# A change to a kernel

A Trainium2 kernel in Tile for eight cores. Each change is traced through the code before it is run; then its result is given, and at the end why.

## The inputs

From the reference program:

~~~python
D_MODEL = 1024
BATCH = 1
SEQ = 512
DEPTH = 1
SSD_EXPAND = 2
D_INNER = SSD_EXPAND * D_MODEL
SSD_HEAD_DIM = 64
SSD_HEADS = D_INNER // SSD_HEAD_DIM
SSD_GROUPS = 8
SSD_STATE = 128
SSD_CONV = 5
SSD_CHUNK = 128
CONV_DIM = D_INNER + 2 * SSD_GROUPS * SSD_STATE
ATTN_HEAD_DIM = 64
ATTN_Q_HEADS = D_MODEL // ATTN_HEAD_DIM
ATTN_KV_HEADS = 4
ATTN_WIDTH = ATTN_Q_HEADS * ATTN_HEAD_DIM
KV_WIDTH = ATTN_KV_HEADS * ATTN_HEAD_DIM
WINDOW = 128
BLOCK = 128
N_BUCKETS = 32
MAX_DISTANCE = 128
D_FF = 4 * D_MODEL
EPS = 1e-6
IN_SPLITS = (D_INNER, CONV_DIM, 2 * SSD_HEADS, ATTN_WIDTH, KV_WIDTH, KV_WIDTH, 2 * D_MODEL)
N_IN = sum(IN_SPLITS)
kernel_name = 'hybrid_ssd_swa_encoder'
_drawn_inputs = setup_float32
def setup_float32(seed: int = 0) -> dict:
    key = jax.random.key(0)
    ks = jax.random.split(key, 24)
    f32 = jnp.float32
    nrm = lambda k, shape, s: jax.random.normal(k, shape, f32) * s
    gain = lambda k, shape: 1.0 + 0.05 * jax.random.normal(k, shape, f32)
    dt0 = jnp.exp(jax.random.uniform(ks[10], (DEPTH, 2, SSD_HEADS), f32, math.log(1e-3), math.log(1e-1)))
    return {
        'x': jax.random.normal(ks[0], (BATCH, SEQ, D_MODEL), f32),
        'pre_mix_norm': gain(ks[1], (DEPTH, D_MODEL)),
        'w_in': nrm(ks[2], (DEPTH, D_MODEL, N_IN), D_MODEL ** -0.5),
        'b_gate': nrm(ks[3], (DEPTH, 2 * D_MODEL), 0.1),
        'conv_w': nrm(ks[4], (DEPTH, SSD_CONV, 1, CONV_DIM), SSD_CONV ** -0.5),
        'conv_b': nrm(ks[5], (DEPTH, CONV_DIM), 0.02),
        'dt_bias': dt0 + jnp.log(-jnp.expm1(-dt0)),
        'a_log': jnp.log(jax.random.uniform(ks[6], (DEPTH, 2, SSD_HEADS), f32, 1.0, 16.0)),
        'd_skip': gain(ks[7], (DEPTH, SSD_HEADS)),
        'ssd_norm': gain(ks[8], (DEPTH, D_INNER)),
        'w_ssd_out': nrm(ks[9], (DEPTH, D_INNER, D_MODEL), D_INNER ** -0.5),
        'attn_sink': nrm(ks[11], (DEPTH, ATTN_Q_HEADS), 0.5),
        'rel_bias_table': nrm(ks[12], (N_BUCKETS, ATTN_Q_HEADS), 0.5),
        'w_attn_out': nrm(ks[13], (DEPTH, ATTN_WIDTH, D_MODEL), ATTN_WIDTH ** -0.5),
        'w_o': nrm(ks[14], (DEPTH, D_MODEL, D_MODEL), D_MODEL ** -0.5),
        'post_mix_norm': gain(ks[15], (DEPTH, D_MODEL)),
        'pre_mlp_norm': gain(ks[16], (DEPTH, D_MODEL)),
        'w_mlp_in': nrm(ks[17], (DEPTH, D_MODEL, D_FF), D_MODEL ** -0.5),
        'w_mlp_out': nrm(ks[18], (DEPTH, D_FF, D_MODEL), D_FF ** -0.5),
        'post_mlp_norm': gain(ks[19], (DEPTH, D_MODEL)),
    }
def setup_float32(seed=0):
    import zlib
    import numpy as np
    out = dict(_drawn_inputs(seed))
    spreads = {}
    factors = {'d_skip': 3.011, 'attn_sink': 8.0, 'conv_b': 2.76}
    for name, (base, spread) in spreads.items():
        noise = np.random.default_rng([zlib.crc32(name.encode()), seed]).standard_normal(out[name].shape)
        drawn = base * np.exp(spread * noise) if base else spread * noise
        out[name] = __import__('jax').numpy.asarray(drawn.astype(out[name].dtype))
    for name, factor in factors.items():
        out[name] = (out[name] * factor).astype(out[name].dtype)
    return out
def setup_inputs():
    return {k: jnp.asarray(v).astype(jnp.bfloat16) for k, v in setup_float32(0).items()}
~~~

## The kernel

This version passes the check below. Parts that the changes do not touch are left out, as marked.

~~~python
from concourse import mybir
import concourse.bass as bass
import numpy as np
import ml_dtypes
BF = mybir.dt.bfloat16
F32 = mybir.dt.float32
OP = mybir.AluOpType
AF = mybir.ActivationFunctionType
AX = mybir.AxisListType
ALL = ("core_a", "core_b", "hbm")
NEG = -1e30
EPS = 1e-6
# ... lines 13 to 23 left out
def _constants():
    i = np.arange(128)
    ident = np.eye(128)
# ... lines 27 to 32 left out
    for dh in range(8):
        sel[dh, dh, :] = 1.0
        sel[8 + dh, dh, :] = 1.0
    ind = np.zeros((8, 4, 128))
    for hl in range(2):
        for c in range(4):
            ind[hl * 4 + c, c, :] = 1.0
    hot = np.zeros((128, 512))
    for m in range(511):
        rel = m - 255
        n = abs(rel)
        if n > 128:
            hot[32, m] = NEG
        else:
            b = max(k for k in range(16) if BUCKET_START[k] <= n)
            hot[b + (16 if rel > 0 else 0), m] = 1.0
    bf = lambda a: np.ascontiguousarray(a).astype(ml_dtypes.bfloat16)
    return (bf(np.concatenate([ident, upper, lower, mask_f, mask_b], 1)), bf(sel[0:16].reshape(16, -1)),
            bf(ind.reshape(8, -1)), bf(hot[0:33]))
def kernel(tc, ins, outs):
    nc = tc.nc
    V, S, G, T = nc.vector, nc.scalar, nc.gpsimd, nc.tensor
    GROUP = [list(range(8))]
    pid = nc.partition_id()
    cdram, sdram, idram, hdram = (nc.inline_tensor(c, name="const%d" % i) for i, c in enumerate(_constants()))
    x = ins["x"][0]
    w_in = ins["w_in"][0].rearrange("(k p) c -> p k c", p=128)
    with tc.sbuf_pool(name="sb", bufs=1) as sb, \
            tc.sbuf_pool(name="wk", bufs=2) as wk, \
            tc.psum_pool(name="pm", bufs=3) as pm, \
            tc.psum_pool(name="pt", bufs=1) as pt, \
            tc.psum_pool(name="pa", bufs=2) as pa, \
            tc.tile_pool(name="dr", bufs=1, space=bass.MemoryType.DRAM) as dr:
        def mm(shape=(128, 512), dt=F32):
            return pm.tile(list(shape), dt, name="mm")
        tpt = pt.tile([128, 2, 512], BF, name="tpt")
        turn = [0]
        def tp(shape):
            turn[0] ^= 1
            n = int(np.prod(shape[1:]))
            v = tpt[0:shape[0], turn[0], 0:n]
            if len(shape) == 2:
                return v
            return v.rearrange("p (a b) -> p a b", a=shape[1])
        def at():
# ... lines 78 to 84 stand in the diff
        wps = at()[:, 0]
        for i in range(8):
            T.matmul(wps, warm[:, 0:128], warm[:], start=True, stop=True)
        xh = sb.tile([128, 2, 4, 1024], BF, name="xh", tag="a16")
        xt = xh[:, 0]
        for t in range(4):
            nc.sync.dma_start(out=xt[:, t, :], in_=x[t * 128:(t + 1) * 128, :])
        cst = sb.tile([128, 640], BF, name="cst")
        S.dma_start(out=cst[:, 0:128], in_=cdram[:, 0:128])
        S.preload_act_table_set("natural_log_exp_and_others")
        ident, upper, lower, mask_f, mask_b = (cst[:, 128 * n:128 * n + 128] for n in range(5))
        def rows(ap, k):
            return ap.rearrange("(k p) -> k p", k=k)
        g1r = sb.tile([8, 128], BF, name="g1r")
        S.dma_start(out=g1r[:], in_=rows(ins["pre_mix_norm"][0], 8))
        tab = sb.tile([64, 2], BF, name="tab")
        G.memset(tab[32:33, :], 1.0)
        S.dma_start(out=tab[0:32, :], in_=ins["rel_bias_table"][:, :])
        hot = sb.tile([33, 512], BF, name="hot")
        S.dma_start(out=hot[:], in_=hdram[:, :])
        small = sb.tile([128, 16], BF, name="small")
        m8 = sb.tile([128, 4, 8, 128], BF, name="m8", tag="m8")
        sel0, selb, wq = m8[:, 0], m8[:, 1], m8[:, 2]
        wkk = m8[:, 3].rearrange("p k (a f) -> p k a f", a=2)
        csr = sb.tile([128, 512], BF, name="csr", tag="csr")
        for t_ in (csr, sel0, selb):
            V.memset(t_[:] if t_ is csr else t_, 0.0)
        prow = sb.tile([32, 128], BF, name="prow")
        G.memset(prow[:], 0.0)
        cw = ins["conv_w"][0, :, 0, :]
        cb = ins["conv_b"][0]
        ch_off = [pid * 256, pid * 256 + 128, pid * 128 + 2048, pid * 128 + 3072]
        for t in range(4):
            G.dma_start(out=prow[5 * t:5 * t + 5, :], in_=cw[:, bass.ds(ch_off[t], 128)])
        G.dma_start(out=prow[20:22, :], in_=rows(cb[bass.ds(pid * 256, 256)], 2))
        G.dma_start(out=prow[22:24, :], in_=cb[2048:4096].rearrange("(h c) -> h c", h=2)[:, bass.ds(pid * 128, 128)])
        G.dma_start(out=prow[24:26, :], in_=rows(ins["ssd_norm"][0], 2))
        G.dma_start(out=prow[26:28, :], in_=rows(ins["b_gate"][0][bass.ds(pid * 256, 256)], 2))
        dsk = sb.tile([128, 4], BF, name="dsk")
        G.dma_start(out=dsk[:], in_=ins["d_skip"][0:1, :].broadcast_to([128, 4]))
        snk = sb.tile([128, 2], BF, name="snk")
        G.dma_start(out=snk[:], in_=ins["attn_sink"][0:1, :].broadcast_to([128, 2]))
        xo = sb.tile([64, 1024], BF, name="xo", tag="sq")
        G.dma_start(out=xo[:], in_=x[bass.ds(pid * 64, 64), :])
        prow2 = sb.tile([24, 128], BF, name="prow2")
        for n, nm in enumerate(("post_mix_norm", "pre_mlp_norm", "post_mlp_norm")):
            G.dma_start(out=prow2[8 * n:8 * n + 8, :], in_=rows(ins[nm][0], 8))
        wxz = sb.tile([128, 8, 512], BF, name="wxz", tag="wxz")
        wgb = sb.tile([128, 8, 512], BF, name="wgb", tag="wgb")
        wvd = sb.tile([128, 8, 72], BF, name="wvd")
        kvh = pid // 2
        def wload(out, col, n):
            nc.sync.dma_start(out=out, in_=w_in[:, :, bass.ds(col, n)])
        for d in range(2):
            wload(wvd[:, :, 64 + 4 * d:68 + 4 * d], pid * 4 + (W_DT + 32 * d), 4)
        wload(wvd[:, :, 0:64], kvh * 64 + W_V, 64)
        nc.sync.dma_start(out=small[:, 0:8].rearrange("p (d r) -> p d r", d=2), in_=ins["dt_bias"][0].unsqueeze(0).broadcast_to([128, 2, 4]))
        nc.sync.dma_start(out=small[:, 8:16].rearrange("p (d r) -> p d r", d=2), in_=ins["a_log"][0].unsqueeze(0).broadcast_to([128, 2, 4]))
        wload(wgb[:, :, 0:128], pid * 128 + W_B, 128)
        nc.sync.dma_start(out=cst[:, 128:], in_=cdram[:, 128:])
        wload(wgb[:, :, 128:256], pid * 128 + W_C, 128)
        for t_ in (sel0, selb):
            nc.sync.dma_start(out=t_[0:16].rearrange("p a b -> p (a b)"), in_=sdram[:, :])
        nc.sync.dma_start(out=csr[32:40, :], in_=idram[:, :])
        wload(wxz[:, :, 0:256], pid * 256 + W_X, 256)
        wload(wq, pid * 128 + W_Q, 128)
        wload(wkk[:, :, 0, :], kvh * 64 + W_K, 64)
        tabb = sb.tile([64, 2, 128], BF, name="tabb")
        V.tensor_copy(tabb[0:33], tab[0:33, :].unsqueeze(2).broadcast_to([33, 2, 128]))
        scr = dr.tile([2, 128, 512], BF, name="scr")
        vec = sb.tile([128, 2, 512], BF, name="vec", tag="v2")
        bias = sb.tile([128, 2, 386], BF, name="bias")
        def bulk(out, name, k0, c0=0, c1=1024):
            k = out.shape[1]
            return nc.sync.dma_start(out=out, in_=ins[name][0].rearrange("(k p) c -> p k c", p=128)[:, k0:k0 + k, c0:c1])
        def behind(inst, *after):
            for a_ in after:
                tc.add_manual_dep(inst.ins, a_.ins.name, mybir.DependencyInfo(mybir.DependencyClass.Sync, mybir.DependencyReason.DATA), reason="load after exchange")
        w1_home = ["w1a", "w1e", "cv", "m8", "hT", "wxz", "wgb", "Es"]
        w2_home = ["ecs", "hx", "wa0", "wa1", "ws0", "ws1", "ws2", "ws3"]
        w1, w2 = [], []
        def load_w1(i):
            w = sb.tile([128, 8, 512], BF, name="w1_%d" % i, tag=w1_home[i])
            i_ = bulk(w[:], "w_mlp_in", 0, 512 * i, 512 * i + 512)
            w1.append(w)
            return i_
        def load_w2(i):
            w = sb.tile([128, 4, 1024], BF, name="w2_%d" % i, tag=w2_home[i])
            i_ = bulk(w[:], "w_mlp_out", 4 * i)
            w2.append(w)
            return i_
        ones = sb.tile([128, 3, 128], BF, name="ones")
        for n, val in enumerate((1.0, 1.0 / 256, 1.0 / 1024)):
            G.memset(ones[:, n], val)
        ones1, ones256, ones1024 = (ones[:, n] for n in range(3))
        ss = sb.tile([128, 4], F32, name="ss")
        rs = sb.tile([128, 4], F32, name="rs")
# ... lines 182 to 213 stand in the diff
            flat = scr[a].flatten()
            nc.sync.dma_start(out=bias[:, a, 1:385],
                        in_=flat[127:127 + 128 * 511].rearrange("(p f) -> p f", f=511)[:, 0:384])
            V.tensor_copy(bias[:, a, 0:1], snk[:, a:a + 1])
            V.tensor_copy(bias[:, a, 385:386], snk[:, a:a + 1])
        wload(wgb[:, :, 256:512], pid * 256 + W_G, 256)
        wao = [sb.tile([128, 4, 1024], BF, name="wao%d" % i, tag="wa%d" % i) for i in range(2)]
        wso = [sb.tile([128, 4, 1024], BF, name="wso%d" % i, tag="ws%d" % i) for i in range(4)]
        for i in range(2):
            bulk(wao[i][:], "w_attn_out", 4 * i)
        for i in range(4):
            bulk(wso[i][:], "w_ssd_out", 4 * i)
        wo = sb.tile([128, 8, 1024], BF, name="wo", tag="a16")
# ... lines 227 to 277 stand in the diff
        V.scalar_tensor_tensor(out=dtv[:], in0=dtr[:], scalar=0.0, in1=dtl[:], op0=OP.max, op1=OP.add)
        ea = sm("ea", F32, (128, 8))
        S.activation(ea[:], small[:, 8:16], AF.Exp)
        av, ah, al = sm("av"), sm("ah", BF), sm("al", BF)
        V.scalar_tensor_tensor(out=av[:], in0=dtv[:], scalar=-1.0, in1=ea[:].unsqueeze(1).broadcast_to([128, 4, 8]), op0=OP.mult, op1=OP.mult)
        V.tensor_copy(ah[:], av[:])
        V.tensor_tensor(out=al[:], in0=av[:], in1=ah[:], op=OP.subtract)
# ... lines 285 to 290 stand in the diff
                T.matmul(csp[:, 0, :, 4 * d:4 * d + 4], tri, src[:, :, 4 * d:4 * d + 4], start=n == 0, stop=n == 1)
        for n, src in enumerate((ah, al)):
            T.matmul(csp[:, 1], ones1, src[:], start=n == 0, stop=n == 1)
        cs = sm("cs", F32, (128, 2, 4, 8))
        V.tensor_copy(cs[:], csp[:])
        cshl = sm("cshl", BF, (128, 4, 16))
        V.tensor_copy(cshl[:, :, 0:8], cs[:, 0])
        V.tensor_tensor(out=cshl[:, :, 8:16], in0=cs[:, 0], in1=cshl[:, :, 0:8], op=OP.subtract)
        sbias, bhl = sm("sbias"), sm("bhl", BF, (128, 8, 2, 4))
        V.tensor_tensor(out=sbias[:], in0=lndt[:], in1=cs[:, 0], op=OP.subtract)
        sbv = sbias[:].rearrange("p c d -> p d c")
        V.tensor_copy(bhl[:, :, 0], sbv)
        V.tensor_tensor(out=bhl[:, :, 1], in0=sbv, in1=bhl[:, :, 0], op=OP.subtract)
        wsum, wexp, dec = sm("wsum"), sm("wexp", BF), sm("dec")
# ... lines 305 to 326 stand in the diff
            d = dh // 4
            lo = 128 if d == 0 else 0
            e2 = at()
            ep, dp = e2[:, 0, 0:384], e2[:, 1]
            T.matmul(ep, sel0[:, dh, :], csr[:, lo:lo + 384], start=True, stop=True)
            S.activation(ecs[:, dh, :], ep, AF.Exp)
            T.matmul(dp, selb[:, dh, :], csr[:], start=True, stop=False)
            T.matmul(dp.rearrange("p (c l) -> p c l", c=4), ident,
                     (mask_f if d == 0 else mask_b).unsqueeze(1).broadcast_to([128, 4, 128]), start=False, stop=True)
# ... lines 336 to 391 stand in the diff
            lo = 129 if b == 0 else 0
            wd = nk * 128 + 1
            q0 = 0 if b == 0 else 1
            sp = at()
            for a in range(2):
                T.matmul(sp[:, a, 0:wd], ident, bias[:, a, lo:lo + wd], start=True, stop=False)
            for a in range(2):
                T.matmul(sp[:, a, q0:q0 + nk * 128], qT[64 * a:64 * a + 64, b * 128:(b + 1) * 128],
                         kT[64 * a:64 * a + 64, k0 * 128:(k1 + 1) * 128], start=False, stop=True)
            nm = wk.tile([128, 2], F32, name="nm")
            V.tensor_reduce(out=nm[:], in_=sp[:, :, 0:wd], axis=AX.X, op=OP.max, negate=True)
            p = wk.tile([128, 2, 385], BF, name="p")
            den = wk.tile([128, 2], F32, name="den")
# ... lines 405 to 452 stand in the diff
        for q in range(2):
            yp = mm()
            for c in range(4):
                for j in range(2):
                    r = 2 * q + j
                    terms = [(xtok[:, c, q, 64 * j:64 * j + 64], Ms[:, r, c * 128:(c + 1) * 128])]
                    if c > 0:
                        terms.append((hst[:, 0, c, 64 * r:64 * r + 64], cwt[:, r, (c - 1) * 128:c * 128]))
                    if c < 3:
                        terms.append((hst[:, 1, c, 64 * r:64 * r + 64], cwt[:, 4 + r, c * 128:(c + 1) * 128]))
                    for n, (l, rr) in enumerate(terms):
                        T.matmul(yp[64 * j:64 * j + 64, c * 128:(c + 1) * 128], l, rr, start=n == 0, stop=n == len(terms) - 1)
            u = wk.tile([128, 512], BF, name="u", tag="u")
            V.scalar_tensor_tensor(out=u[:], in0=xc[:, q, :], scalar=dskf[:, q:q + 1], in1=yp[:], op0=OP.mult, op1=OP.add)
            V.tensor_tensor(out=u2[:, q, :], in0=u[:], in1=zs[:, q, :], op=OP.mult)
            S.activation(sq[:, q, :], u2[:, q, :], AF.Square)
        vp = mm()
        for q in range(2):
            T.matmul(vp[:], ones256, sq[:, q, :], start=q == 0, stop=q == 1)
        yl = sb.tile([128, 512], F32, name="yl", tag="f1")
        yr = sb.tile([128, 512], BF, name="yr", tag="yr")
        S.activation(yl[:], vp[:], AF.Ln, bias=eps[:])
        S.activation(yr[:], yl[:], AF.Exp, scale=-0.5)
        sendY = sb.tile([128, 8, 2, 64], BF, name="sendY")
        for q in range(2):
            V.scalar_tensor_tensor(out=sendY[:, :, q, :], in0=u2[:, q, :].rearrange("p (s f) -> p s f", s=8),
                                   scalar=pf[:, NW + q:NW + q + 1], in1=yr[:].rearrange("p (s f) -> p s f", s=8),
                                   op0=OP.mult, op1=OP.mult)
        recvA = sb.tile([128, 8, 3, 64], BF, name="recvA")
        recvY = sb.tile([128, 8, 2, 64], BF, name="recvY")
        def a2a(dst, src):
            with tc.collective(replica_groups=GROUP, shared_outs=[dst], sems=1) as cc:
                (rsem,) = cc.sems
                inc = cc.remote_dma_broadcast_einops(dst, src, remote_sem=rsem, rearrange="R p S f -> S p R f")
                cc.wait_inc(rsem, inc, acquire=[dst])
        def fl(t):
            return t[:].rearrange("p s a f -> p s (a f)")
        a2a(fl(recvA), fl(sendA))
        a2a(fl(recvY), fl(sendY))
        xop = tp([128, 8, 64])
        for k in range(8):
            T.transpose(xop[:, k, :], xo[:, k * 128:(k + 1) * 128], ident[0:64, 0:64])
        xoT = sb.tile([128, 8, 64], BF, name="xoT")
        V.tensor_copy(xoT[:], xop[:])
        pat = mm((128, 8, 64))
        for j in range(8):
            for k in range(8):
                T.matmul(pat[:, j, :], wao[k // 4][:, k % 4, j * 128:(j + 1) * 128], recvA[:, k, 0, :], start=k == 0, stop=k == 7)
        pps2 = tp([128, 24])
        T.transpose(pps2[:], prow2[:], ident[0:24, 0:24])
        pg = sb.tile([128, 24], F32, name="pg")
        V.tensor_copy(pg[:], pps2[:])
        ga = sb.tile([128, 8, 64], F32, name="ga", tag="f0")
        V.scalar_tensor_tensor(out=ga[:].rearrange("p (r a) f -> p r (a f)", a=2), in0=recvA[:, 4:8, 1:3, :].rearrange("p r a f -> p r (a f)"), scalar=1.0,
                               in1=pat[:].rearrange("p (r a) f -> p r (a f)", a=2), op0=OP.add, op1=OP.mult)
        pss = mm((128, 8, 64))
        first = None
        for j in range(8):
            for k in range(16):
                m_ = T.matmul(pss[:, j, :], wso[k // 4][:, k % 4, j * 128:(j + 1) * 128], recvY[:, k // 2, k % 2, :], start=k == 0, stop=k == 15)
                first = m_ if (j, k) == (0, 0) else first
        behind(load_w1(7), first)
        for i in range(4):
            behind(load_w2(i), first)
        for i in range(4, 8):
            load_w2(i)
        gs = sb.tile([128, 8, 64], F32, name="gs", tag="f1")
        V.scalar_tensor_tensor(out=gs[:].rearrange("p (r a) f -> p r (a f)", a=2), in0=recvA[:, 0:4, 1:3, :].rearrange("p r a f -> p r (a f)"), scalar=1.0,
                               in1=pss[:].rearrange("p (r a) f -> p r (a f)", a=2), op0=OP.add, op1=OP.mult)
        mT = sb.tile([128, 8, 64], BF, name="mT", tag="cbs")
        V.tensor_tensor(out=mT[:], in0=gs[:], in1=ga[:], op=OP.add)
        pmx = mm((128, 8, 64))
        for j in range(8):
            for k in range(8):
                T.matmul(pmx[:, j, :], wo[:, k, j * 128:(j + 1) * 128], mT[:, k, :], start=k == 0, stop=k == 7)
        def gbc(off):
            return pg[:, off:off + 8].unsqueeze(2).broadcast_to([128, 8, 64])
        def rms(src, scale, name):
            q = sb.tile([128, 8, 64], BF, name=name + "q", tag="nq")
            S.activation(q[:], src, AF.Square, scale=scale)
            vps = mm((128, 64))
            for j in range(8):
                T.matmul(vps[:], ones1024, q[:, j, :], start=j == 0, stop=j == 7)
            l = sb.tile([128, 64], F32, name=name + "l")
            rr = sb.tile([128, 64], F32, name=name + "r")
            S.activation(l[:], vps[:], AF.Ln, bias=eps[:])
            S.activation(rr[:], l[:], AF.Exp, scale=-0.5)
            return rr[:].unsqueeze(1).broadcast_to([128, 8, 64])
        g2h = sb.tile([128, 8], F32, name="g2h")
        V.tensor_scalar(out=g2h[:], in0=pg[:, G2:G2 + 8], scalar1=0.5, scalar2=None, op0=OP.mult)
        r2 = rms(pmx[:], 0.5, "n2")
        t2 = sb.tile([128, 8, 64], F32, name="t2", tag="f0")
        V.tensor_tensor(out=t2[:], in0=pmx[:], in1=g2h[:].unsqueeze(2).broadcast_to([128, 8, 64]), op=OP.mult)
        V.tensor_tensor(out=t2[:], in0=t2[:], in1=r2, op=OP.mult)
        x2 = sb.tile([128, 8, 64], F32, name="x2", tag="x2")
        V.tensor_tensor(out=x2[:], in0=t2[:], in1=xoT[:], op=OP.add)
        r3 = rms(x2[:], 1.0, "n3")
        t3 = sb.tile([128, 8, 64], F32, name="t3", tag="f1")
        V.tensor_tensor(out=t3[:], in0=x2[:], in1=gbc(G3), op=OP.mult)
        h2 = sb.tile([128, 512], BF, name="h2", tag="yr")
        V.tensor_tensor(out=h2[:].rearrange("p (j f) -> p j f", j=8), in0=t3[:], in1=r3, op=OP.mult)
        h2v = h2[:].rearrange("p (j f) -> p j f", j=8)
        hid = sb.tile([128, 32, 64], BF, name="hid", tag="z4")
        for q in range(4):
            ps = mm((128, 8, 64))
            for f in range(8 * q, 8 * q + 8):
                for k in range(8):
                    T.matmul(ps[:, f % 8, :], w1[f // 4][:, k, (f % 4) * 128:(f % 4) * 128 + 128], h2v[:, k, :],
                             start=k == 0, stop=k == 7)
            rl = wk.tile([128, 8, 64], BF, name="rl", tag="u")
            S.activation(rl[:], ps[:], AF.Relu)
            V.tensor_tensor(out=hid[:, 8 * q:8 * q + 8, :], in0=rl[:], in1=rl[:], op=OP.mult)
        zt = sb.tile([1, 128], BF, name="zt")
        G.memset(zt[:], 0.0)
        pf2 = mm((128, 8, 64))
        T.matmul(pf2[:].rearrange("p a b -> p (a b)"), zt[:], hid[0:1, 0:8, :].rearrange("p a b -> p (a b)"), start=True, stop=False)
        for f in range(32):
            for j in range(8):
                T.matmul(pf2[:, j, :], w2[f // 4][:, f % 4, j * 128:(j + 1) * 128], hid[:, f, :], start=False, stop=f == 31 and j == 7)
        pfv = pf2[:]
        r4 = rms(pfv, 1.0, "n4")
        t4 = sb.tile([128, 8, 64], F32, name="t4", tag="f0")
        V.tensor_tensor(out=t4[:], in0=pfv, in1=gbc(G4), op=OP.mult)
        V.tensor_tensor(out=t4[:], in0=t4[:], in1=r4, op=OP.mult)
        o = sb.tile([128, 8, 64], BF, name="o", tag="csr")
        V.tensor_tensor(out=o[:], in0=t4[:], in1=x2[:], op=OP.add)
        op_ = tp([128, 4, 128])
        o2 = sb.tile([128, 4, 2, 64], BF, name="o2", tag="cbs")
        V.tensor_copy(o2[:], o[:].rearrange("p (b a) f -> p a b f", b=2))
        for a in range(4):
            T.transpose(op_[:, a, :], o2[:, a].rearrange("p b f -> p (b f)"), ident)
        ot = sb.tile([128, 512], BF, name="ot", tag="yr")
        V.tensor_copy(ot[:], op_[:].rearrange("p a b -> p (a b)"))
        oall = sb.tile([128, 8, 512], BF, name="oall", tag="wxz")
        with tc.collective(replica_groups=GROUP, shared_outs=[oall[:]], sems=1) as cc:
            (rsem,) = cc.sems
            inc = cc.remote_dma_broadcast_einops(oall[:], ot[:], remote_sem=rsem, repeat="R p f -> S p R f")
            cc.wait_inc(rsem, inc, acquire=[oall[:]])
        dst = outs[0][0].rearrange("(r t) (b f) -> b t r f", t=64, b=2)
        nc.sync.dma_start(out=dst[0], in_=oall[0:64])
        S.dma_start(out=dst[1], in_=oall[64:128])
        sched.__exit__(None, None, None)
~~~

## The check

Each version is built for the chip and then run in the instruction-level simulator with its race detector on. The run must end, and the outputs must be finite and agree with the reference within bounds. A version can fail by a data race, a semaphore race, a deadlock, NaN or inf, wrong values, a read of memory that it has not written, or a refusal by the build. The simulator fills memory that was never written with NaN and refuses most reads of bytes that still belong to an earlier tile. Tile gives a tile its slot at its first write; tiles of one tag take their slots in the order in which the code first writes them, while other ready work may be reordered; a deadlock over slots is found when the kernel is built.

## Change 1, to the kernel above

~~~diff
--- before.py
+++ after.py
@@ -78,7 +78,7 @@
             return pa.tile([128, 2, 512], F32, name="at")
         eps = sb.tile([128, 1], F32, name="eps")
         V.memset(eps[:], EPS)
-        sched = tc.manual_schedule(engines={mybir.EngineType.Activation})
+        sched = tc.manual_schedule(engines={mybir.EngineType.Activation, mybir.EngineType.PE})
         sched.__enter__()
         warm = sb.tile([128, 512], BF, name="warm", tag="sq")
         V.memset(warm[:], 0.0)
@@ -182,32 +182,39 @@
         lnv = sb.tile([128, 4], F32, name="lnv")
         hT = sb.tile([128, 8, 512], BF, name="hT", tag="hT")
         g1f = sb.tile([128, 8], F32, name="g1f")
-        with tc.high_priority():
+        junk = sb.tile([128, 2, 1024], BF, name="junk", tag="z4")
+        with tc.high_priority(), tc.manual_schedule(engines={mybir.EngineType.DVE}):
             hp = [mm((128, 2, 512), BF) for _ in range(3)] + [pa.tile([128, 2, 2, 512], BF, name="at")[:, 0]]
-            gps = tp([128, 8])
-            T.transpose(gps[:], g1r[:], ident[0:8, 0:8])
-            V.tensor_copy(g1f[:], gps[:])
+            def evac(k, h):
+                src, dst, g = hp[k // 2][:, k % 2, 256 * h:256 * h + 256], hT[:, k, 256 * h:256 * h + 256], g1f[:, k:k + 1]
+                if h == 1 and k in (1, 4, 7):
+                    S.activation(dst, src, AF.Copy, scale=g)
+                else:
+                    V.tensor_scalar(out=dst, in0=src, scalar1=g, scalar2=None, op0=OP.mult)
             for t in range(4):
+                S.activation(junk[:, t % 2], xt[:, t, :], AF.Square, accum_out=ss[:, t:t + 1])
+                S.activation(lnv[:, t:t + 1], ss[:, t:t + 1], AF.Ln, bias=eps[:], scale=1.0 / 1024)
+                S.activation(rs[:, t:t + 1], lnv[:, t:t + 1], AF.Exp, scale=-0.5)
+                V.tensor_scalar(out=xh[:, 1, t], in0=xt[:, t, :], scalar1=rs[:, t:t + 1], scalar2=None, op0=OP.mult)
+                if t == 2:
+                    for k in range(3):
+                        evac(k, 0)
+                if t == 3:
+                    for k in range(3, 8):
+                        evac(k, 0)
                 for k in range(8):
-                    T.transpose(hp[k // 2][:, k % 2, t * 128:(t + 1) * 128], xt[:, t, k * 128:(k + 1) * 128], ident)
+                    T.transpose(hp[k // 2][:, k % 2, t * 128:(t + 1) * 128], xh[:, 1, t, k * 128:(k + 1) * 128], ident)
+                if t == 0:
+                    gps = tp([128, 8])
+                    T.transpose(gps, g1r[:], ident[0:8, 0:8])
+                if t == 1:
+                    V.tensor_copy(g1f[:], gps)
             for k in range(8):
-                g = g1f[:, k:k + 1]
-                if k in (1, 4, 7):
-                    if k == 1:
-                        for t in range(4):
-                            S.activation(xh[:, 1, t], xt[:, t, :], AF.Square, accum_out=ss[:, t:t + 1])
-                    if k == 4:
-                        S.activation(lnv[:], ss[:], AF.Ln, bias=eps[:], scale=1.0 / 1024)
-                        S.activation(rs[:], lnv[:], AF.Exp, scale=-0.5)
-                    S.activation(hT[:, k, :], hp[k // 2][:, k % 2, :], AF.Copy, scale=g)
-                else:
-                    last_ev = V.tensor_scalar(out=hT[:, k, :], in0=hp[k // 2][:, k % 2, :], scalar1=g, scalar2=None, op0=OP.mult)
+                evac(k, 1)
         bp2 = at()
         for a in range(2):
-            bps = bp2[:, a]
-            T.matmul(bps, tabb[0:33, a, :], hot[:], start=True, stop=True)
-            with tc.issue_after(last_ev.ins):
-                V.tensor_copy(vec[:, a, :], bps)
+            T.matmul(bp2[:, a], tabb[0:33, a, :], hot[:], start=True, stop=True)
+            S.copy(vec[:, a, :], bp2[:, a])
             nc.sync.dma_start(out=scr[a], in_=vec[:, a, :])
         wload(wxz[:, :, 256:512], pid * 256, 256)
         for a in range(2):
@@ -227,51 +234,47 @@
         bulk(wo[:], "w_o", 0)
         load_w1(0)
         load_w1(1)
-        def proj(lhs):
-            ps = mm()
-            for k in range(8):
-                T.matmul(ps[:], lhs(k), hT[:, k, :], start=k == 0, stop=k == 7)
-            return ps
+        class Proj:
+            def __init__(self, lhs, done):
+                self.lhs, self.done, self.k = lhs, done, 0
+            def run(self, n=8):
+                if self.k == 0:
+                    self.ps = mm()
+                for _ in range(n):
+                    k = self.k
+                    T.matmul(self.ps[:], self.lhs(k), hT[:, k, :], start=k == 0, stop=k == 7)
+                    self.k += 1
+                if self.k == 8:
+                    self.done(self.ps)
         vps = mm((128, 4, 128))
         for t in range(4):
             for k in range(8):
-                last_v = T.matmul(vps[:, t, 0:72], hT[:, k, t * 128:(t + 1) * 128], wvd[:, k, :], start=k == 0, stop=k == 7)
-        rsh = sb.tile([128, 2, 4], BF, name="rsh")
-        V.tensor_copy(rsh[:, 0], rs[:])
-        V.tensor_tensor(out=rsh[:, 1], in0=rs[:], in1=rsh[:, 0], op=OP.subtract)
-        rbp = mm((128, 4, 128))
-        for t in range(4):
-            for n in range(2):
-                with tc.issue_after(last_v.ins):
-                    T.matmul(rbp[:, t, :], rsh[:, n, t:t + 1].broadcast_to([128, 128]), ident, start=n == 0, stop=n == 1)
-        rbc = sb.tile([128, 512], F32, name="rbc", tag="f0")
-        V.tensor_copy(rbc[:], rbp[:].rearrange("p a b -> p (a b)"))
-        vd = sb.tile([128, 4, 72], F32, name="vd")
-        V.tensor_tensor(out=vd[:], in0=vps[:, :, 0:72], in1=rs[:].unsqueeze(2).broadcast_to([128, 4, 72]), op=OP.mult)
+                T.matmul(vps[:, t, 0:72], hT[:, k, t * 128:(t + 1) * 128], wvd[:, k, :], start=k == 0, stop=k == 7)
         vt = sb.tile([128, 4, 64], BF, name="vt")
-        V.tensor_copy(vt[:], vd[:, :, 0:64])
-        pps = tp([128, 32])
-        with tc.issue_after(last_v.ins):
-            T.transpose(pps[:], prow[:], ident[0:32, 0:32])
-        pf = sb.tile([128, 32], F32, name="pf")
-        V.tensor_copy(pf[:], pps[:])
-        CW, CB_, NW, BG, G2, G3, G4 = 0, 20, 24, 26, 0, 8, 16
+        S.copy(vt[:], vps[:, :, 0:64])
         cvb = sb.tile([128, 4, 516 + 640], BF, name="cvb", tag="cv")
         dg = cvb[:, :, 516:].rearrange("p t (k c) -> p t k c", k=5)
         ucv = cvb[:, :, 0:516]
-        for t in range(4):
-            for k in range(5):
-                (G if t < 2 else V).tensor_scalar(out=dg[:, t, k, :], in0=ident, scalar1=pf[:, 5 * t + k:5 * t + k + 1],
-                                scalar2=None, op0=OP.mult)
-        bgh = sb.tile([128, 2], F32, name="bgh")
-        V.tensor_scalar(out=bgh[:], in0=pf[:, BG:BG + 2], scalar1=0.5, scalar2=None, op0=OP.mult)
-        dskf = sb.tile([128, 2], F32, name="dskf")
-        for j in range(2):
-            V.tensor_copy(dskf[64 * j:64 * j + 64, :], dsk[64 * j:64 * j + 64, :].rearrange("p (h j) -> p h j", j=2)[:, :, j])
+        G.memset(ucv[:, :, 0:2], 0.0)
+        G.memset(ucv[:, :, 514:516], 0.0)
+        conv_lhs = [lambda k: wxz[:, k, 0:128], lambda k: wxz[:, k, 128:256], lambda k: wgb[:, k, 0:128], lambda k: wgb[:, k, 128:256]]
+        def to_ucv(t, eng):
+            def f(ps):
+                eng(ucv[:, t, 2:514], ps[:])
+            return f
+        px = [Proj(conv_lhs[t], to_ucv(t, V.tensor_copy)) for t in range(4)]
+        qk = sb.tile([128, 2, 512], BF, name="qk", tag="x2")
+        qT, kT = qk[:, 0], qk[:, 1]
+        pq = Proj(lambda k: wq[:, k, :], lambda ps: V.tensor_scalar(out=qT, in0=ps[:], scalar1=0.125, scalar2=None, op0=OP.mult))
+        V.tensor_copy(wkk[:, :, 1, :], wkk[:, :, 0, :])
+        pk = Proj(lambda k: wkk[:, k, :, :].rearrange("p a b -> p (a b)"), lambda ps: V.tensor_copy(kT, ps[:]))
+        zr = sb.tile([128, 4, 512], BF, name="zr", tag="z4")
+        pz = [Proj(lambda k, t=t: wxz[:, k, 256 + t * 128:384 + t * 128], lambda ps, t=t: V.tensor_copy(zr[:, t], ps[:])) for t in range(2)]
+        pg_ = [Proj(lambda k, t=t: wgb[:, k, 256 + t * 128:384 + t * 128], lambda ps, t=t: S.copy(zr[:, 2 + t], ps[:])) for t in range(2)]
         def sm(name, dt=F32, shape=(128, 4, 8)):
             return sb.tile(list(shape), dt, name=name)
         dtr, dta, dte, dtl, dtv = sm("dtr"), sm("dta"), sm("dte"), sm("dtl"), sm("dtv")
-        V.tensor_tensor(out=dtr[:], in0=vd[:, :, 64:72], in1=small[:, 0:8].unsqueeze(1).broadcast_to([128, 4, 8]), op=OP.add)
+        V.tensor_tensor(out=dtr[:], in0=vps[:, :, 64:72], in1=small[:, 0:8].unsqueeze(1).broadcast_to([128, 4, 8]), op=OP.add)
         V.scalar_tensor_tensor(out=dta[:], in0=dtr[:], scalar=-1.0, in1=dtr[:], op0=OP.mult, op1=OP.min)
         S.activation(dte[:], dta[:], AF.Exp)
         S.activation(dtl[:], dte[:], AF.Ln, bias=1.0)
@@ -285,6 +288,23 @@
         dtm, lndt = sm("dtm"), sm("lndt")
         V.tensor_scalar(out=dtm[:], in0=dtv[:], scalar1=1e-18, scalar2=None, op0=OP.max)
         S.activation(lndt[:], dtm[:], AF.Ln)
+        px[2].run(4)
+        pps = tp([128, 32])
+        T.transpose(pps, prow[:], ident[0:32, 0:32])
+        pf = sb.tile([128, 32], F32, name="pf")
+        V.tensor_copy(pf[:], pps)
+        CW, CB_, NW, BG, G2, G3, G4 = 0, 20, 24, 26, 0, 8, 16
+        for t in range(4):
+            for k in range(5):
+                (G if t < 2 else V).tensor_scalar(out=dg[:, t, k, :], in0=ident, scalar1=pf[:, 5 * t + k:5 * t + k + 1],
+                                scalar2=None, op0=OP.mult)
+        bgh = sb.tile([128, 2], F32, name="bgh")
+        V.tensor_scalar(out=bgh[:], in0=pf[:, BG:BG + 2], scalar1=0.5, scalar2=None, op0=OP.mult)
+        dskf = sb.tile([128, 2], F32, name="dskf")
+        for j in range(2):
+            V.tensor_copy(dskf[64 * j:64 * j + 64, :], dsk[64 * j:64 * j + 64, :].rearrange("p (h j) -> p h j", j=2)[:, :, j])
+        px[2].run(4)
+        px[3].run(4)
         csp = mm((128, 2, 4, 8))
         for d, tri in ((0, upper), (1, lower)):
             for n, src in enumerate((ah, al)):
@@ -305,22 +325,16 @@
         V.tensor_tensor(out=wsum[:], in0=sbias[:], in1=cs[:, 1], op=OP.add)
         S.activation(wexp[:], wsum[:], AF.Exp)
         S.activation(dec[:], cs[:, 1], AF.Exp)
+        px[3].run(4)
         crp = tp([16, 4, 128])
         for c in range(4):
             T.transpose(crp[:, c, :], cshl[:, c, :], ident)
-        V.tensor_copy(csr[0:16, :], crp[:].rearrange("p a b -> p (a b)"))
+        V.tensor_copy(csr[0:16, :], crp.rearrange("p a b -> p (a b)"))
         for h in range(2):
             brp = tp([40, 4, 128])
             for dh in range(4):
                 T.transpose(brp[32:40, dh, :], bhl[:, 4 * h + dh].rearrange("p a b -> p (a b)"), ident)
             V.tensor_copy(selb[32:40, 4 * h:4 * h + 4], brp[32:40])
-        G.memset(ucv[:, :, 0:2], 0.0)
-        G.memset(ucv[:, :, 514:516], 0.0)
-        xc = sb.tile([128, 4, 512], BF, name="xc")
-        conv_lhs = [lambda k: wxz[:, k, 0:128], lambda k: wxz[:, k, 128:256], lambda k: wgb[:, k, 0:128], lambda k: wgb[:, k, 128:256]]
-        for t in (2, 3, 0, 1):
-            ps = proj(conv_lhs[t])
-            V.tensor_tensor(out=ucv[:, t, 2:514], in0=ps[:], in1=rbc[:], op=OP.mult)
         Es = sb.tile([128, 8, 512], BF, name="Es", tag="Es")
         ecs = sb.tile([128, 8, 512], BF, name="ecs", tag="ecs")[:, :, 0:384]
         def decay(dh):
@@ -336,56 +350,63 @@
             S.activation(Es[:, dh, :], dp, AF.Exp)
             if d == 1:
                 G.tensor_tensor(out=Es[:, dh - 4, :], in0=Es[:, dh - 4, :], in1=Es[:, dh, :], op=OP.add)
-        for dh in (0, 4, 1, 5, 2, 6, 3, 7):
-            decay(dh)
-        V.tensor_copy(wkk[:, :, 1, :], wkk[:, :, 0, :])
-        qk = sb.tile([128, 2, 512], BF, name="qk", tag="x2")
-        qT, kT = qk[:, 0], qk[:, 1]
-        ps = proj(lambda k: wq[:, k, :])
-        V.scalar_tensor_tensor(out=qT, in0=ps[:], scalar=0.125, in1=rbc[:], op0=OP.mult, op1=OP.mult)
-        ps = proj(lambda k: wkk[:, k, :, :].rearrange("p a b -> p (a b)"))
-        V.tensor_tensor(out=kT, in0=ps[:], in1=rbc[:], op=OP.mult)
-        for t in (2, 3, 0, 1):
+        def conv(t):
             cps = mm()
             for k in range(5):
                 T.matmul(cps[:], dg[:, t, k, :], ucv[:, t, k:k + 512], start=k == 0, stop=k == 4)
-            S.activation(xc[:, t, :], cps[:], AF.Silu, bias=pf[:, CB_ + t:CB_ + t + 1])
+            return lambda: S.activation(xc[:, t, :], cps[:], AF.Silu, bias=pf[:, CB_ + t:CB_ + t + 1])
+        xc = sb.tile([128, 4, 512], BF, name="xc")
+        px[0].run(8)
+        decay(0)
+        px[1].run(4)
+        decay(4)
+        px[1].run(4)
+        decay(1)
+        pq.run(4)
+        decay(5)
+        pq.run(4)
+        decay(2)
+        pk.run(4)
+        decay(6)
+        pk.run(4)
+        decay(3)
+        silu_b = conv(2)
+        decay(7)
+        silu_c = conv(3)
+        silu_b()
+        silu_c()
+        conv(0)()
+        conv(1)()
+        S.preload_act_table_set("natural_log_exp_and_others")
         sendA = sb.tile([128, 8, 3, 64], BF, name="sendA")
-        S.preload_act_table_set("natural_log_exp_and_others")
         xtok = sb.tile([128, 4, 3, 128], BF, name="xtok")
-        for c in range(4):
+        hx = sb.tile([128, 2, 2, 4, 256], BF, name="hx", tag="hx")
+        xw = hx[:, 0].rearrange("p d c (r f) -> p c d r f", f=64)
+        hst = hx[:, 1]
+        cbs = sb.tile([128, 512], BF, name="cbs", tag="cbs")
+        def token_major(c):
             xp = tp([128, 3, 128])
             for t in range(3):
                 T.transpose(xp[:, t, :], xc[:, t, c * 128:(c + 1) * 128], ident)
-            V.tensor_copy(xtok[:, c], xp[:])
-        hx = sb.tile([128, 2, 2, 4, 256], BF, name="hx", tag="hx")
-        xw = hx[:, 0].rearrange("p d c (r f) -> p c d r f", f=64)
-        hst = hx[:, 1]
-        for c in range(4):
+            V.tensor_copy(xtok[:, c], xp)
             for d in range(2):
                 if (d == 0 and c == 3) or (d == 1 and c == 0):
                     continue
                 G.tensor_tensor(out=xw[:, c, d], in0=xtok[:, c, 0:2, :].rearrange("p a (b f) -> p (a b) f", b=2),
                                 in1=wexp[:, c, 4 * d:4 * d + 4].unsqueeze(2).broadcast_to([128, 4, 64]), op=OP.mult)
-        cbp = mm((128, 4, 128))
-        for c in range(4):
-            T.matmul(cbp[:, c, :], xc[:, 2, c * 128:(c + 1) * 128], xc[:, 3, c * 128:(c + 1) * 128], start=True, stop=True)
-        cbs = sb.tile([128, 512], BF, name="cbs", tag="cbs")
-        S.copy(cbs[:], cbp[:].rearrange("p a b -> p (a b)"))
-        for d in range(2):
-            order = [0, 1, 2] if d == 0 else [3, 2, 1]
+        def state(d, n):
+            c = ([0, 1, 2] if d == 0 else [3, 2, 1])[n]
             nxt = 1 if d == 0 else -1
-            for n, c in enumerate(order):
-                sp = mm((128, 256))
-                T.matmul(sp[:], xtok[:, c, 2, :], xw[:, c, d].rearrange("p a b -> p (a b)"), start=True, stop=True)
-                if n == 0:
-                    V.tensor_copy(hst[:, d, c + nxt, :], sp[:])
-                else:
-                    tmp = wk.tile([128, 256], F32, name="stmp")
-                    V.tensor_tensor(out=tmp[:].rearrange("p (a b) -> p a b", a=4),
-                                    in0=hst[:, d, c, :].rearrange("p (a b) -> p a b", a=4),
-                                    in1=dec[:, c, 4 * d:4 * d + 4].unsqueeze(2).broadcast_to([128, 4, 64]), op=OP.mult)
-                    V.tensor_tensor(out=hst[:, d, c + nxt, :], in0=sp[:], in1=tmp[:], op=OP.add)
+            sp = mm((128, 256))
+            T.matmul(sp[:], xtok[:, c, 2, :], xw[:, c, d].rearrange("p a b -> p (a b)"), start=True, stop=True)
+            if n == 0:
+                V.tensor_copy(hst[:, d, c + nxt, :], sp[:])
+            else:
+                tmp = wk.tile([128, 256], F32, name="stmp")
+                V.tensor_tensor(out=tmp[:].rearrange("p (a b) -> p a b", a=4),
+                                in0=hst[:, d, c, :].rearrange("p (a b) -> p a b", a=4),
+                                in1=dec[:, c, 4 * d:4 * d + 4].unsqueeze(2).broadcast_to([128, 4, 64]), op=OP.mult)
+                V.tensor_tensor(out=hst[:, d, c + nxt, :], in0=sp[:], in1=tmp[:], op=OP.add)
         def scores(b):
             k0, k1 = max(b - 1, 0), min(b + 1, 3)
             nk = k1 - k0 + 1
@@ -405,48 +426,79 @@
             for a in range(2):
                 S.activation(p[:, a, 0:wd], sp[:, a, 0:wd], AF.Exp, bias=nm[:, a:a + 1], accum_out=den[:, a:a + 1])
             return b, p, den, k0, nk, q0
-        def attend(b, p, den, k0, nk, q0):
-            rv = wk.tile([128, 2], F32, name="rv")
-            V.reciprocal(rv[:], den[:])
-            po = mm((128, 2, 64))
+        def turned(b, p, den, k0, nk, q0):
             pT = wk.tile([128, 2, 3, 128], BF, name="pT")
             for a in range(2):
                 pp = tp([128, 3, 128])
                 for k in range(nk):
                     T.transpose(pp[:, k, :], p[:, a, q0 + k * 128:q0 + (k + 1) * 128], ident)
                 V.tensor_copy(pT[:, a, 0:nk, :], pp[:, 0:nk, :])
+            return b, pT, den, k0, nk
+        def values(b, pT, den, k0, nk):
+            rv = wk.tile([128, 2], F32, name="rv")
+            V.reciprocal(rv[:], den[:])
+            po = mm((128, 2, 64))
             for a in range(2):
                 for k in range(nk):
                     T.matmul(po[:, a, :], pT[:, a, k, :], vt[:, k0 + k, :], start=k == 0, stop=k == nk - 1)
             on = wk.tile([128, 2, 64], BF, name="on")
             V.tensor_tensor(out=on[:], in0=po[:], in1=rv[:].unsqueeze(2).broadcast_to([128, 2, 64]), op=OP.mult)
+            return b, on
+        def back(b, on):
             oT = tp([128, 128])
             T.transpose(oT, on[:].rearrange("p a f -> p (a f)"), ident)
             V.tensor_copy(sendA[:, 2 * b:2 * b + 2, 0, :], oT.rearrange("p (s f) -> p s f", s=2))
-        cur = scores(0)
-        for b in range(4):
-            nxt_ = scores(b + 1) if b < 3 else None
-            attend(*cur)
-            cur = nxt_
+        sc0 = scores(0)
+        cbp = mm((128, 4, 128))
+        for c in range(4):
+            T.matmul(cbp[:, c, :], xc[:, 2, c * 128:(c + 1) * 128], xc[:, 3, c * 128:(c + 1) * 128], start=True, stop=True)
+        V.tensor_copy(cbs[:], cbp[:].rearrange("p a b -> p (a b)"))
+        token_major(0)
+        token_major(3)
+        sc1 = scores(1)
+        token_major(1)
+        token_major(2)
         for r in range(4):
             for d in range(2):
                 dh = 4 * d + r
                 lo = 128 if d == 0 else 0
-                V.tensor_tensor(out=ecs[:, dh, :], in0=xc[:, 3, lo:lo + 384], in1=ecs[:, dh, :], op=OP.mult)
+                (V if d == 0 else G).tensor_tensor(out=ecs[:, dh, :], in0=xc[:, 3, lo:lo + 384], in1=ecs[:, dh, :], op=OP.mult)
             V.tensor_tensor(out=Es[:, r, :], in0=Es[:, r, :], in1=cbs[:], op=OP.mult)
         cwt, Ms = ecs, Es
-        zr = sb.tile([128, 4, 512], BF, name="zr", tag="z4")
-        for t in range(4):
-            ps = proj((lambda k: wxz[:, k, 256 + t * 128:384 + t * 128]) if t < 2 else (lambda k: wgb[:, k, t * 128:t * 128 + 128]))
-            V.tensor_tensor(out=zr[:, t, :], in0=ps[:], in1=rbc[:], op=OP.mult)
+        pg_[0].run(8)
+        t0 = turned(*sc0)
+        pg_[1].run(4)
+        state(0, 0)
+        state(1, 0)
+        v0 = values(*t0)
+        sc2 = scores(2)
+        t1 = turned(*sc1)
+        pg_[1].run(4)
+        state(0, 1)
+        state(1, 1)
+        back(*v0)
+        v1 = values(*t1)
+        sc3 = scores(3)
+        pz[0].run(4)
+        t2_ = turned(*sc2)
+        pz[0].run(4)
+        state(0, 2)
+        state(1, 2)
+        back(*v1)
+        v2 = values(*t2_)
+        pz[1].run(4)
+        t3_ = turned(*sc3)
+        pz[1].run(4)
+        back(*v2)
+        back(*values(*t3_))
         for i in range(2, 7):
             load_w1(i)
+        for t in range(2):
+            S.activation(sendA[:, :, 1 + t, :], zr[:, 2 + t, :].rearrange("p (s f) -> p s f", s=8), AF.Tanh,
+                         bias=bgh[:, t:t + 1], scale=0.5)
         zs = sb.tile([128, 2, 512], BF, name="zs")
         for t in range(2):
             S.activation(zs[:, t, :], zr[:, t, :], AF.Silu)
-        for t in range(2):
-            S.activation(sendA[:, :, 1 + t, :], zr[:, 2 + t, :].rearrange("p (s f) -> p s f", s=8), AF.Tanh,
-                         bias=bgh[:, t:t + 1], scale=0.5)
         S.preload_act_table_set("natural_log_exp_and_others")
         u2 = sb.tile([128, 2, 512], BF, name="u2", tag="v2")
         sq = sb.tile([128, 2, 512], BF, name="sq", tag="sq")
~~~

### Trace

1. The hunks, in order.
 - Hunk 1: the schedule opened by `sched` covers Activation and PE, up to the final `sched.__exit__`.
 - Hunk 2: adds `junk` (tag `z4`); `xh[:, 1, t]` becomes x times `rs`; transposes read it into `hp` (three `mm` banks and half an `at`); `evac` in halves into `hT`; DVE in code order inside this block; `vec` is copied by ACT.
 - Hunk 3: class `Proj`; `rbc`, `vd`, `rsh` and `issue_after` go; `vt`, `dtr` read `vps` directly; `zr` and `qk` are created earlier.
 - Hunk 4: `pps`, `pf`, `dg`, `bgh`, `dskf` move between halves of `px[2]`.
 - Hunk 5: second half of `px[3]` before `crp`; the old `ucv` loop goes.
 - Hunk 6: decays interleaved with projections, `conv` closures, `token_major`, `state`.
 - Hunk 7: `attend` is split into `turned`, `values`, `back`; half of the `ecs` products go to GpSimd; `pg_`, `pz` interleaved; Tanh before Silu.

2. Hunk 2, data. For t=0: Square gives `ss[:, 0:1]`, then Ln, Exp, then DVE writes `xh[:, 1, 0]`, then 8 transposes read it. `g1f` is copied at t==1, and its first reader is `evac(0, 0)` at t==2. `evac(k, 0)` reads columns 0:256, written by t=0 and t=1. `evac(k, 1)` reads 256:512, after t=3. All of `hT` is written: 8 k by 2 halves. The DVE order is xh0, xh1, g1f, xh2, evac 0..2, xh3, evac 3..7, then second halves; PE supplies each input earlier in its own order. Does PE write a bank while DVE reads its other half? Accesses by two engines to one bank of one tensor are serialised by the tracker, so this closes.

3. Hunk 2, slots. `junk` is 2*1024*2 = 4096 bytes; `zr` is 4*512*2 = 4096, and so is `hid` (32*64*2). Code order of first writes is `junk`, `zr`, `hid`; the last reader of `zr` is the Silu/Tanh group, well before `hid`. No read of `junk` exists. Closed.

4. Hunk 3. Is the norm factor applied exactly once now? `hT` carries `rs` and the gain; `ucv`, `qT`, `kT`, `zr`, `vt` and `dtr` no longer multiply by `rbc` or `rs`. No remaining printed line reads `rbc`, `vd`, `last_v` or `last_ev`. Values stay equal up to rounding.

5. `mm` has 3 slots, and PE is now in code order. Trips: `vps` (freed by `vt`, `dtr`), `px[2]` open, `px[3]` open, `csp`. `csp` needs a fourth tile: `vps` is freed by the ACT copy and the DVE add, neither of which needs a later PE instruction. `ah`, `al` come from `vps` alone. Middle: `conv(2)` and `conv(3)` each hold a tile until `silu_b()`, `silu_c()`; `conv(0)` takes the slot of `pk`, freed by `V.tensor_copy(kT, ps[:])`, and `conv(1)` takes the slot freed by `silu_b`. Late: `pg_[1]` is open while `state(0, 0)`, `state(1, 0)` and `values(*t0)` need tiles; `state(0, 0)` is freed by the copy into `hst`. No cycle here. Split accumulations sit in separate banks, so another group's `start=True` cannot clear their bits: the Trainium skill's PSUM page confines that clearing to one 2 KiB bank.

6. `at` and `wk` slots. `scores(2)` needs `p` and `den` of block 0 freed: `turned(*sc0)` and `values(*t0)` precede it. `scores(3)` follows `turned(*sc1)` and `values(*t1)`. `pT` and `on` each have at most two live. Decays take alternate `at` slots, freed by their two Exps. Closed.

7. Hunk 7, operands. `(V if d == 0 else G).tensor_tensor(out=ecs...)` reads `xc` and `ecs`, both in SBUF, so GpSimd touches no PSUM. `cbs` is now copied by DVE. `load_w1(2..6)` reuses `cv`, `m8`, `hT`, `wxz`, `wgb`; every `run` on those has been written in code by then. Closed.

8. Hunk 1 reaches beyond the changed regions, so the unchanged tail must be tested in PE code order. Tag `sq` in pool `sb` (`bufs=1`) has three tiles:
 - `warm = sb.tile([128, 512], BF, name="warm", tag="sq")`
 - `xo = sb.tile([64, 1024], BF, name="xo", tag="sq")`
 - `sq = sb.tile([128, 2, 512], BF, name="sq", tag="sq")`
 One slot serves them in that order of first write: the memset, the GpSimd-queue DMA of `x`, then the Square into `sq`.

9. Who releases `xo`? Its only reader is `T.transpose(xop[:, k, :], xo[:, k * 128:(k + 1) * 128], ident[0:64, 0:64])`, eight times. A tile's release depends on all its accessors, so `xo` keeps the slot until the eighth transpose. These lines stand after both `a2a` calls.

10. Who writes and reads `sq`? `S.activation(sq[:, q, :], u2[:, q, :], AF.Square)` writes it in the q loop. `T.matmul(vp[:], ones256, sq[:, q, :], start=q == 0, stop=q == 1)` reads it. Both stand before the `xo` transposes in code.

11. Could the transposes run early? Before the change PE was not in the schedule, and the transposes needed only `xo`, `ident` and the `tpt` half, none of which depends on `sq`. The scheduler could lift them ahead of the `vp` matmuls, after which the Square got its slot. After the change PE issues in code order: `yp` matmuls, two `vp` matmuls, then the eight `xo` transposes. The `with tc.high_priority(), tc.manual_schedule(...DVE)` block is over by then, and the outer schedule is still open.

12. Closing the chain. The first Square (q=0) needs the `sq` slot; the slot needs `xo` released; the release needs the eighth transpose; the transposes stand behind `vp` q=0 on PE; that matmul needs `sq[:, 0, :]` from the Square. This is a cycle of Square, `vp`, transposes and release. Is there any second slot? The pool is `sb` with `bufs=1`. Could `sq` be first written before `xo`? First writes within a tag follow code order, and the `xo` DMA stands far earlier. Neither escape exists.

13. Remaining tags with the same shape, briefly. `f0` is now `ga`, `t2`, `t4`: `ga` is last read for `mT`, before `t2`. `v2`: `vec` is read by the `scr` DMAs long before `u2`. `yr`: `yr`, `h2`, `ot` are each consumed before the next. `cbs`: the `Es` products precede `mT`. `xo` alone is read after its successor's use.

14. Weighing. The cycle over tag `sq` is certain on every schedule that keeps PE in code order, and it is a matter of slots, so the build should find it before any simulation. No illegal operand, missing name or race turned up in the printed lines to come ahead of it. The forecast is a deadlock at build: the Square into `sq` waits for `xo`, whose transposes wait behind the `vp` matmuls.

Verdict before the run: it deadlocks (chance of passing: 4 in 100).

### Result

The version deadlocked.

~~~text
concourse.bass_interp.DeadlockException: Deadlock detected!
Tile w2_4_1128 (needed by I-1129, InstDMACopy from kernel.py::159) is waiting for a slot of tag 'ws0' of pool 'sb' (bufs=1); all of that tag's slots are held by wso0_297.
Tile w2_5_1130 (needed by I-1131, InstDMACopy from kernel.py::159) is waiting for a slot of tag 'ws1' of pool 'sb' (bufs=1); all of that tag's slots are held by wso1_298.
Tile w2_6_1132 (needed by I-1133, InstDMACopy from kernel.py::159) is waiting for a slot of tag 'ws2' of pool 'sb' (bufs=1); all of that tag's slots are held by wso2_299.
Tile w2_7_1134 (needed by I-1135, InstDMACopy from kernel.py::159) is waiting for a slot of tag 'ws3' of pool 'sb' (bufs=1); all of that tag's slots are held by wso3_300.
Tile sq_837 (needed by I-862, InstActivation from kernel.py::520) is waiting for a slot of tag 'sq' (without tag= or offset=, a tile's tag is its name) of pool 'sb' (bufs=1); all of that tag's slots are held by xo_169.
If the tiles on a line above must be live at the same time, raise bufs= for their tag or give some of them another tag.
Core 0, ins I-887, InstActivation from kernel.py::520 deadlocked waiting for instruction I-862, InstActivation from kernel.py::520 to start in instruction I-887
Core 0, ins I-889, InstMatmult from kernel.py::523 deadlocked waiting for instruction I-862, InstActivation from kernel.py::520 to complete in instruction I-889
Core 0, ins I-890, InstMatmult from kernel.py::523 deadlocked waiting for instruction I-887, InstActivation from kernel.py::520 to complete in instruction I-890
Core 0, ins I-890, InstMatmult from kernel.py::523 deadlocked waiting for instruction I-889, InstMatmult from kernel.py::523 to start in instruction I-890
Core 0, ins I-893, InstActivation from kernel.py::526 deadlocked waiting for instruction I-890, InstMatmult from kernel.py::523 to complete in instruction I-893
[cut]
~~~

## Trying a fix

Step 12 found this fault: `sq_837`, needed by I-862, waits for `xo_169`, while I-890 waits behind I-889 on PE. The four `w2` lines look downstream; the message is cut. The repair must issue the `xo` transposes before `yp` and `vp`, keeping the PE schedule.

~~~diff
--- before.py
+++ after.py
@@ -501,4 +501,9 @@
             S.activation(zs[:, t, :], zr[:, t, :], AF.Silu)
         S.preload_act_table_set("natural_log_exp_and_others")
+        xop = tp([128, 8, 64])
+        for k in range(8):
+            T.transpose(xop[:, k, :], xo[:, k * 128:(k + 1) * 128], ident[0:64, 0:64])
+        xoT = sb.tile([128, 8, 64], BF, name="xoT")
+        V.tensor_copy(xoT[:], xop[:])
         u2 = sb.tile([128, 2, 512], BF, name="u2", tag="v2")
         sq = sb.tile([128, 2, 512], BF, name="sq", tag="sq")
@@ -542,9 +547,4 @@
         a2a(fl(recvA), fl(sendA))
         a2a(fl(recvY), fl(sendY))
-        xop = tp([128, 8, 64])
-        for k in range(8):
-            T.transpose(xop[:, k, :], xo[:, k * 128:(k + 1) * 128], ident[0:64, 0:64])
-        xoT = sb.tile([128, 8, 64], BF, name="xoT")
-        V.tensor_copy(xoT[:], xop[:])
         pat = mm((128, 8, 64))
         for j in range(8):
~~~

The eight transposes need only `xo`, `ident` and a `tpt` half, so they finish and release `xo` before any `yp` matmul. The Square can then take the `sq` slot. No tile or byte is added, and the sequence of `tp` halves is unchanged, since no `tp` call lies between the old and new places. The remaining risk is a race or wrong value that the deadlock hid; no other printed tag shows this inversion. Chance of passing: 86 in 100.

The patched version passed the check.

The run confirms that the cycle over tag `sq` is gone and that it hid no second fault from the check; the patched version was not run on a chip. The patch cures the fault, with PE still in the schedule. "The repair must issue the `xo` transposes before `yp` and `vp`" is too strong: before the `vp` matmuls is enough, and a tag of its own for `xo` would serve if space allows.

## Why change 1 failed

The rule that decides the case is that a tile's slot passes on only after all accessors of its holder, while an engine under `manual_schedule` keeps code order. Together the two let a reader's place in the code hold a slot. In the first kernel the same late transposes stand after the `vp` matmuls, but PE was outside the manual schedule, so they could be ordered ahead.

On a chip. The build stops while the instructions are being ordered, so no program exists and nothing reaches a chip.

The trace in hindsight. The forecast was right. Steps 8 to 12 decided it, and the message names the two tiles of that cycle.

Step 13 names only some of the shared tags, but its conclusion that `xo` alone is read after its successor's use holds. The `wso` tiles on `ws0` to `ws3`, which it does not list, are last read by the `pss` matmuls, and the `w2` tiles that take their slots are read only after those; `prow2` shares its tag with no other tile.

Step 5 has two slips that do not change its result: `px[2]` has run all eight of its matmuls before `csp`, so it is no longer open there, and `ah` and `al` depend on `small` as well as on `vps`. Step 5 and step 6 settle slots for `mm`, `at` and `wk` by order of code; the printed part of the message lists no waiting tile from those pools, and the patched version, which leaves them alone, passes. Step 11's account of the old order is borne out by the first kernel's pass: it has the same three tiles on `sq`, so its Square could get the slot only after those transposes.

To carry over. When an engine is put under a manual schedule, check for each shared tag whether any access on that engine to the tile whose slot the new tile takes is written after an instruction on that engine that waits, directly or through other engines, for the new tile.
